# A change to a kernel

A Trainium2 kernel in raw Bass. Each change is traced through the code before it is run; then its result is given, and at the end why.

## The inputs

From the reference program:

~~~python
D_MODEL = 1024
BATCH = 1
SEQ = 1024
DEPTH = 2
GRID_W = 64
CTX_LEN = 256
N_MIXERS = 2
MIXER_MLA = 0
MIXER_CONV = 1
N_HEADS = 8
QK_NOPE = 128
QK_ROPE = 64
V_HEAD = 128
Q_LORA = 256
KV_LORA = 128
CONV_W = 3
D_FF = ((8 * D_MODEL + 3 * 256 - 1) // (3 * 256)) * 256
ROPE_THETA = 10000.0
NORM_EPS = 1e-6
Q_BLOCK = 128
ATTN_SCALE = 1.0 / math.sqrt(QK_NOPE + QK_ROPE)
N_MLA_LAYERS = (DEPTH + N_MIXERS - 1) // N_MIXERS
N_CONV_LAYERS = DEPTH // N_MIXERS
kernel_name = "hybrid_mla_shortconv_dit_block"
_drawn_inputs = setup_inputs
def setup_inputs(seed: int = 0) -> dict:
    key = jax.random.key(seed)
    ks = jax.random.split(key, 24)
    f32 = jnp.float32
    def nrm(k, shape, scale):
        return jax.random.normal(k, shape, f32) * scale
    def gain(k, shape):
        return 1.0 + 0.02 * jax.random.normal(k, shape, f32)
    d = D_MODEL
    return {
        "x": nrm(ks[0], (BATCH, SEQ, d), 1.0),
        "c": nrm(ks[1], (BATCH, d), 1.0),
        "ctx": nrm(ks[2], (BATCH, CTX_LEN, d), 1.0),
        "c_ctx": nrm(ks[3], (d,), 1.0),
        "ada_w": nrm(ks[4], (DEPTH, d, 6 * d), 0.5 * d ** -0.5),
        "ada_b": nrm(ks[5], (DEPTH, 6 * d), 0.02),
        "norm_mix": gain(ks[6], (DEPTH, d)),
        "norm_ffn": gain(ks[7], (DEPTH, d)),
        "mla_w_dq": nrm(ks[8], (N_MLA_LAYERS, d, Q_LORA), d ** -0.5),
        "mla_q_norm": gain(ks[9], (N_MLA_LAYERS, Q_LORA)),
        "mla_w_uq": nrm(ks[10], (N_MLA_LAYERS, Q_LORA, N_HEADS * (QK_NOPE + QK_ROPE)), Q_LORA ** -0.5),
        "mla_w_dkv": nrm(ks[11], (N_MLA_LAYERS, d, KV_LORA + QK_ROPE), d ** -0.5),
        "mla_kv_norm": gain(ks[12], (N_MLA_LAYERS, KV_LORA)),
        "mla_w_ukv": nrm(ks[13], (N_MLA_LAYERS, KV_LORA, N_HEADS * (QK_NOPE + V_HEAD)), KV_LORA ** -0.5),
        "mla_w_o": nrm(ks[14], (N_MLA_LAYERS, N_HEADS * V_HEAD, d), (N_HEADS * V_HEAD) ** -0.5),
        "conv_w_in": nrm(ks[15], (N_CONV_LAYERS, d, 3 * d), d ** -0.5),
        "conv_w": nrm(ks[16], (N_CONV_LAYERS, CONV_W, d), CONV_W ** -0.5),
        "conv_w_out": nrm(ks[17], (N_CONV_LAYERS, d, d), d ** -0.5),
        "ffn_w_gate": nrm(ks[18], (DEPTH, d, D_FF), d ** -0.5),
        "ffn_w_up": nrm(ks[19], (DEPTH, d, D_FF), d ** -0.5),
        "ffn_w_down": nrm(ks[20], (DEPTH, D_FF, d), D_FF ** -0.5),
        "final_norm": gain(ks[21], (d,)),
    }
def setup_inputs(seed=0):
    import zlib
    import numpy as np
    out = dict(_drawn_inputs(seed))
    spreads = {}
    factors = {'ctx': 6.91,
     'norm_mix': 4.946,
     'norm_ffn': 6.331,
     'mla_q_norm': 8.0,
     'mla_kv_norm': 8.0,
     'final_norm': 2.752}
    for name, (base, spread) in spreads.items():
        noise = np.random.default_rng([zlib.crc32(name.encode()), seed]).standard_normal(out[name].shape)
        drawn = base * np.exp(spread * noise) if base else spread * noise
        out[name] = __import__('jax').numpy.asarray(drawn.astype(out[name].dtype))
    for name, factor in factors.items():
        out[name] = (out[name] * factor).astype(out[name].dtype)
    return out
~~~

## The kernel

This version passes the check below. Parts that the changes do not touch are left out, as marked.

~~~python
from collections import defaultdict
from contextlib import ExitStack
import numpy as np
import concourse.bass as bass
from concourse import mybir
F32 = mybir.dt.float32
F32R = mybir.dt.float32r
ALU = mybir.AluOpType
ACT = mybir.ActivationFunctionType
AX_X = mybir.AxisListType.X
P = 128
D = 1024
T = 1024
TC = 256
TK = T + TC
KD = D // P
HT = 512
HEADS = 8
NOPE, ROPE, VH = 128, 64, 128
QL, KVL = 256, 128
QK = QL // P
FF = 2816
FFN_BLOCKS = FF // (2 * P)
CONV_BLOCKS = D // (2 * P)
EPS = 1e-6
SCALE = float(1.0 / np.sqrt(NOPE + ROPE))
KT = TK // P
HW = 2 * P + P + 2 * P
SHIFT1, SCALE1, GATE1, SHIFT2, SCALE2, GATE2 = range(6)
N_PE_MOD = 2 * KD
N_ATT_MOD = 4 * KD
PRO_TILES = 4
W_KV, W_KR, W_Q0, W_Q1 = range(PRO_TILES)
MASK16 = [(p + 16) % 32 for p in range(32)]
COND = 32
SEL_BANK = (4, 5)
def mod_col(layer, group):
    return (layer * 6 + group) * KD
class Counts:
    def __init__(self):
        self.n, self.i, self.per, self.start = defaultdict(int), None, {}, {}
    def add(self, name, k=1):
        self.n[name] += k
    def at(self, name, back=0):
        v = self.n[name] - back
        per = self.per.get(name, 0) if self.i is not None else 0
        return self.i * per + v if per else v
    def enter(self, i, per):
        self.i, self.per, self.start = i, per, dict(self.n)
    def leave(self, passes):
        for name, v in list(self.n.items()):
            rise = v - self.start.get(name, 0)
            assert rise == self.per.get(name, 0), (name, rise)
            self.n[name] = self.start.get(name, 0) + rise * passes
# ... lines 55 to 61 stand in the diff
PARTS_AT = {6: (0,), 7: (1,), 8: (2,), 9: (3,), 0: (4,), 1: (5, 6), 2: (7,), 3: (8,), 4: (9, 10), 5: (11,)}
EXP_AT = {9: 0, 2: 1, 4: 2, 6: 3}
EARLY_PARTS = 4
def group_script(gb, last):
    out = []
    def scores(k):
        group = gb + 2 if k >= 6 else gb + 1
        if last and group > 3:
            return
        for n in PARTS_AT[k]:
            out.append(("S", group, n))
            if n % 3 == 2:
                out.append(("M", group, n // 3))
# ... lines 75 to 83 stand in the diff
                out.append(("X", group, EXP_AT[k]))
        scores(k)
        if k == 0:
# ... lines 87 to 103 stand in the diff
            if k in (0, 4):
                out.append(("F", gb, k // 4))
    return out
def head_parity(gb):
    return 0 if gb % 4 in (1, 2) else 1
def pair_leads(gb):
    return head_parity(gb) == 0
PRE_ITEMS = [("HW", -3, 0), ("UV", -3, 0), ("W", -3, 0), ("R", -3, 0), ("Q", -3, 0)]
FIRST_ITEMS = ([item for n in range(9) for item in
                [("S", 0, n)] + ([("M", 0, n // 3)] if n % 3 == 2 else [])
                + ([("X", 0, n // 3 - 1)] if n % 3 == 0 and n else [])]
               + [("R", -3, 1), ("S", 0, 9), ("S", 0, 10), ("X", 0, 2), ("HW", -1, 0), ("Q", -3, 1), ("S", 0, 11),
                  ("W", -1, 0), ("F", -3, 1), ("M", 0, 3), ("X", 0, 3), ("Q", -1, 0),
                  ("Q", -1, 1)]
               + [("S", 1, 0), ("S", 1, 1), ("S", 1, 2), ("M", 1, 0), ("T", 0, 0), ("X", 1, 0), ("S", 1, 3),
                  ("T", 0, 1)])
QUERY_B_SUM, QUERY_B_ROWS = ("S", 0, 2), ("S", 0, 3)
QUERY_B_DIAG, QUERY_B_LAST = ("M", 0, 0), ("M", 0, 1)
TOK_ORDER = (2, 0, 1)
def ring_items(items):
    return [item for item in items if item[0] in RING_KINDS]
def value_parity(gb):
    return 1 if gb in (0, 3) else 0
J_XA, J_CTX, J_XB, J_QA, J_KVC, J_KVA, J_KVB, J_QB, J_MIX = range(9)
def job_cols(j):
    return TC if j in (J_CTX, J_KVC) else HT
def job_n(j):
    return {J_KVC: KVL, J_KVA: KVL, J_KVB: KVL, J_QA: QL, J_QB: QL}.get(j, D)
def job_banks(j):
    if j in (J_KVB, J_QB):
        return 7, 7
    if j < J_MIX:
        return 6, 7
    if j == J_MIX + 7:
        return 2, 3
    return (0, 1) if j % 2 == 0 else (6, 7)
AFTER = [(mod_col(0, SHIFT2), 2), (mod_col(1, SHIFT1), 3), (mod_col(1, SHIFT2), 4)]
GATES = [mod_col(0, GATE1), mod_col(0, GATE2), mod_col(1, GATE1), mod_col(1, GATE2)]
A, B = 0, 1
def wo_at(n):
    return PRO_TILES + (0, 1, 2, 3, 4, 5, 8, 9)[n]
def f0_at(n):
    return PRO_TILES + (n + 6 if n < 2 else n + 8)
CONV_AT = PRO_TILES + 8 + 6 * FFN_BLOCKS
F1_AT = CONV_AT + 6 + 8 * CONV_BLOCKS - 6
def conv_in_at(n):
    return CONV_AT + n if n < 6 else CONV_AT + 6 + 8 * (n // 6 - 1) + 2 + n % 6
def f1_at(n):
    return F1_AT + n
def pair_tiles(at, blk, f):
    return [("gate", f, at(6 * blk + 2 * f), 2 * f), ("up", f, at(6 * blk + 2 * f + 1), 2 * f + 1)]
def conv_tiles(blk, order):
    slot = {("c", 0): 0, ("x", 0): 1, ("b", 0): 6, ("c", 1): 2, ("x", 1): 3, ("b", 1): 7}
    return [(name, f, conv_in_at(6 * blk + 3 * f + "cxb".index(name)), slot[name, f]) for name, f in order]
def tile_stream():
    out = [(("out", 0, "wo", n), wo_at(n), n) for n in range(HEADS)]
    def block(phase, blk, tiles):
        out.extend(((phase, blk, name, f), at, slot) for name, f, at, slot in tiles)
    block("f0", 0, pair_tiles(f0_at, 0, 0) + pair_tiles(f0_at, 0, 1))
    block("f0", 0, [("down", f, f0_at(4 + f), 4 + f) for f in range(2)])
    for blk in range(CONV_BLOCKS):
        block("conv", blk, [("out", f, CONV_AT + 6 + 8 * blk + f, 4 + f) for f in range(2)])
        if blk < CONV_BLOCKS - 1:
            block("conv", blk + 1,
                  conv_tiles(blk + 1, (("c", 0), ("x", 0), ("c", 1), ("x", 1), ("b", 0), ("b", 1))))
    block("f1", 0, pair_tiles(f1_at, 0, 0) + pair_tiles(f1_at, 0, 1))
    block("f1", 0, [("down", f, f1_at(4 + f), 4 + f) for f in range(2)])
    return out
GATE, UP = 0, 1
WINO = FFN_BLOCKS - 1
KH = KD // 2
PRODUCTS = ((GATE, "A11"), (GATE, "A12"), (UP, "A11"), (UP, "A12"), (GATE, "S2"), (GATE, "S3"), (UP, "S2"),
            (UP, "S3"), (GATE, "S1"), (UP, "S1"), (GATE, "A22"), (UP, "A22"), (GATE, "S4"), (UP, "S4"))
PRODUCTS_END = ((GATE, "A11"), (GATE, "A12"), (UP, "A11"), (UP, "A12"), (GATE, "S2"), (GATE, "S3"), (UP, "S2"),
                (UP, "S3"), (GATE, "A22"), (UP, "A22"), (GATE, "S1"), (UP, "S1"), (GATE, "S4"), (UP, "S4"))
WINO_B = {"A11": "B11", "A12": "B21", "S4": "B22", "A22": "T4", "S1": "T1", "S2": "T2", "S3": "T3"}
SUMS = ("S3", "S1", "S2", "S4")
N_PROD = len(PRODUCTS)
READS = (("C11", GATE), ("C11", UP), ("U2", GATE), ("U3", GATE), ("U2", UP), ("U3", UP), ("U5", GATE), ("C22", GATE),
         ("U5", UP), ("C22", UP), ("C21", GATE), ("C21", UP), ("C12", GATE), ("C12", UP))
# ... lines 184 to 240 left out
QUARTER = (slice(HT, HT + QT), slice(HT + QT, T))
# ... lines 242 to 254 left out
def build(nc, x_t, ctx_t, cc, c_row, ada_pe, ada_rows, vec, consts, rope, head_w, stream, out_t):
# ... lines 256 to 296 left out
    qn_hi, qn_lo = pair("qn", [QK, T], K0 + 20480)
    tab = sb("tab", [2, T], F32, K0 + 36864)
# ... lines 299 to 326 left out
    tok_hi, tok_lo = pair("tok", [KT, P], A0 + 40960)
    olat_hi, olat_lo = pair("olat", [HT], A0 + 51200)
    qa = [pair(f"qa{p}", [T], A0 + 55296 + 12288 * p) for p in range(2)]
    qr = [sb(f"qr{p}", [T], F32R, A0 + 55296 + 12288 * p + 8192) for p in range(2)]
# ... lines 331 to 343 left out
    x = sb("x", [KD, T], F32, K0)
    h = sb("h_hi", [KD, T], F32R, B0), sb("h_lo", [KD, T], F32R, H0 + 2048)
# ... lines 346 to 348 left out
    g_hi, g_lo = pair("g", [2, T], G0)
# ... lines 350 to 357 left out
    zb = [sb(f"zb{f}", [T + 2], F32, X0 + 4096 + 4128 * f) for f in range(2)]
# ... lines 359 to 361 left out
    g_full = [sb("g_full0", [2, T], F32, G0), sb("g_full1", [2, T], F32, G0 + 8192)]
# ... lines 363 to 368 left out
    halves = (slice(0, HT), slice(HT, T))
# ... lines 370 to 428 left out
    HALF = (slice(0, HT), slice(HT, T))
# ... lines 430 to 482 left out
    def _(sp):
# ... lines 484 to 591 left out
        def wino_in(s):
            rows = list(ROWS_OF.get(s, ()))
# ... lines 594 to 610 left out
            for n in ROWS_OF.get(s + 1, ())[:1]:
# ... lines 612 to 642 left out
    def _(pe):
# ... lines 644 to 769 left out
        def ring(kind):
# ... lines 771 to 775 left out
            kinds.append(kind)
# ... lines 777 to 806 left out
        def query_item(kind, k):
            bank = ring(kind)
            if kind == "W":
# ... lines 810 to 814 left out
                turned["W"] = C.n["rd"]
            elif kind == "R":
# ... lines 817 to 819 left out
            else:
                pe.wait_ge(rd, C.at("rd", C.n["rd"] - turned["W"]))
# ... lines 822 to 848 left out
        def item(kind, gb, k, last_pass=False):
            if kind == "S":
                return scores_part(gb, k)
            if kind == "T":
                if k == 0:
                    pe.wait_ge(ex, C.at("ex", C.n["ex"] - tiles_done[gb]))
                bank = ring("T")
# ... lines 856 to 860 left out
            elif kind == "PV":
                if last_pass and gb == 3 and k >= 1 and k <= KD:
# ... lines 863 to 867 left out
                mm3(ps[:, 7, :], (tok_hi, tok_lo), (ALL, k, ALL), (pt_hi, pt_lo),
                    (ALL, (10 * gb + k) % 4, ALL), k == 0, k == KT - 1).then_inc(pv, 1)
# ... lines 870 to 881 left out
            elif kind in ("W", "R", "Q"):
                query_item(kind, k)
        def group(gb, last_pass):
            for kind, group_n, k in group_script(gb, last_pass):
                item(kind, group_n, k, last_pass)
        def enter_groups():
# ... lines 888 to 890 left out
            turned["W"] = 0
        turned["W"] = 0
        pe.wait_ge(bias_set, 1)
        item("W", -3, 0)
# ... lines 895 to 899 left out
        item("R", -3, 0)
        job_sum(J_KVB)
        item("Q", -3, 0)
# ... lines 903 to 909 left out
        for b in TOK_ORDER:
            for t in range(min(4, KT - 4 * b)):
# ... lines 912 to 916 left out
        for entry in FIRST_ITEMS:
            if entry == ("R", -3, 1):
# ... lines 919 to 938 left out
        for gb in range(4):
# ... lines 940 to 970 left out
        def inner(phase, half, turn, order, job_at=()):
# ... lines 972 to 1185 left out
    def _(act):
# ... lines 1187 to 1249 left out
        def ring_out(kind, k, gb, par, group_n):
# ... lines 1251 to 1254 left out
            if kind == "W":
                copy(wa_hi[:].rearrange("p k n -> p (k n)"), ps[:, bank, 0:QK * P]).then_inc(ra, 1)
            elif kind == "Q":
                copy(qa[par][0][:, HALF[k]], ps[:, bank, :]).then_inc(ra, 1)
            elif kind == "R":
# ... lines 1260 to 1264 left out
            elif kind == "T":
# ... lines 1266 to 1278 left out
        def prepare(what, n, half=None):
# ... lines 1280 to 1283 left out
        def head_hi(gb):
            C.add("in_head", 64 if pair_leads(gb) else 16)
            act.wait_ge(in_head, C.at("in_head"))
            used = slice(0, HW if pair_leads(gb) else 3 * P)
# ... lines 1288 to 1297 left out
        def item(kind, gb, k, group_n=0):
# ... lines 1299 to 1306 left out
        def group(gb, last_pass, group_n):
            for kind, turn, k in group_script(gb, last_pass):
                item(kind, turn, k, group_n)
                if kind == "PV":
                    if last_pass and (gb, k) in PREP:
# ... lines 1312 to 1343 left out
        kv_squares(J_KVC, T, 1, 1)
# ... lines 1345 to 1347 left out
        item("W", -3, 0)
# ... lines 1349 to 1355 left out
        item("R", -3, 0)
        job_sqrt(J_KVB)
        item("Q", -3, 0)
# ... lines 1359 to 1363 left out
        for at, b in enumerate(TOK_ORDER):
            n = min(4, KT - 4 * b)
# ... lines 1366 to 1383 left out
        for gb in range(4):
# ... lines 1385 to 1664 left out
    def _(dve):
# ... lines 1666 to 1766 left out
        def ring_lo(kind, k, gb, par):
# ... lines 1768 to 1773 left out
            if kind == "R":
                dve.sem_inc(wait_end, 1)
            if kind == "W":
                lo_part(wa_lo[:].rearrange("p k n -> p (k n)"), ps[:, bank, 0:QK * P],
                        wa_hi[:].rearrange("p k n -> p (k n)")).then_inc(rd, 1)
            elif kind == "R":
                nc.vector.stream_shuffle(qsh[k][:], qsb[k][:], MASK16).then_inc(q_sh, 1)
            elif kind == "T":
# ... lines 1782 to 1787 left out
                C.add("q_rot")
                dve.wait_ge(q_rot, C.at("q_rot"))
            rows = (slice(0, ROPE), slice(ROPE, P))
            full, top, low = qsb[k][rows[par], :], qr[par][rows[par], HALF[k]], qr[par][rows[1 - par], HALF[k]]
            own(nc.vector.tensor_copy(top, full))
            last = lo_part(low, full, top)
            if k == 0 and first:
                last.then_inc(q_first, 1)
            elif k == 0:
                own(last)
            else:
                last.then_inc(q_ready, 1)
        def to_x(d, m, gate):
            half = d % 2
            dve.wait_ge(dn, 8 * d + m + 1)
            if d < 2:
                dve.wait_ge(in_x[m], 16)
            nc.vector.scalar_tensor_tensor(out=x[:, m, HALF[half]], in0=ps[:, out_bank(d, m), :],
                                           scalar=mods[:, gate + m:gate + m + 1], in1=x[:, m, HALF[half]],
                                           op0=ALU.mult, op1=ALU.add).then_inc(xe, 1)
        def low(phase, blk, name, f):
            key = (phase, blk, name, f)
            dst = wo_lo if phase == "out" and f < HEADS // 2 else w_lo
            tile_lo(dst[:, TILE_SLOT[key], :], w_hi[:, TILE_SLOT[key], :], TILE_N[key] % 2)
        def split_head(n, half):
            C.add("o_h")
            dve.wait_ge(o_h, C.at("o_h"))
            at = 1 + 2 * n + half
            lo_part(o_lo[:, at, :], o[:, at, :], o_hi[n // 4, half][:, n % 4, :]).then_inc(gl, 1)
        def prepare(what, n, half=None):
            if what == "wo":
                low("out", 0, "wo", n)
            else:
                split_head(n, half)
        def mods_ready():
            first = slice(N_PE_MOD, N_PE_MOD + N_ATT_MOD - 8)
            dve.wait_ge(mod_out, HEADS // 2 - 1)
            own(nc.vector.tensor_tensor(mods[:, first], mods[:, first], adab[:, first], ALU.add))
            scale_vec(2, mods[:, mod_col(0, SCALE2):mod_col(0, SCALE2) + KD], 1).then_inc(sv_set, 1)
        def head_lo(gb):
            C.add("hw_h")
            dve.wait_ge(hw_h, C.at("hw_h"))
            used = slice(0, HW if pair_leads(gb) else 3 * P)
            lo_part(hw_lo[:, used], hraw[:, used], hw_hi[:, used]).then_inc(hw_l, 1)
        def value_lo(par):
            C.add("uv_h")
            dve.wait_ge(uv_h, C.at("uv_h"))
            lo_part(uv[par][1][:], hraw[:, HW:HW + P], uv[par][0][:]).then_inc(uv_l, 1)
        def row_max(j):
            C.add("s_mm")
            dve.wait_ge(s_mm, C.at("s_mm"))
            own(nc.vector.tensor_reduce(mx_raw[:, j % 2:j % 2 + 1], flat[:, TK * (j % 2):TK * (j % 2 + 1)], AX_X,
                                        ALU.max))
            nc.vector.tensor_scalar(nmax[:, j % 2:j % 2 + 1], mx_raw[:, j % 2:j % 2 + 1], -SCALE, None, ALU.mult)\
                .then_inc(mx, 1)
        def row_inverse(gb):
            C.add("ex", 4)
            dve.wait_ge(ex, C.at("ex"))
            first = 4 * (gb % 2)
            own(nc.vector.reciprocal(rinv[:, first:first + 4], rsum[:, first:first + 4]))
            own(nc.vector.tensor_copy(rinv_hi[:], rinv[:, first:first + 4]))
            nc.vector.tensor_tensor(inv_hi[:], ident[:].unsqueeze(1).broadcast_to([P, 4, P]),
                                    rinv_hi[:].bitcast(F32).unsqueeze(2).broadcast_to([P, 4, P]), ALU.mult)
            own(lo_part(rinv_lo[:], rinv[:, first:first + 4], rinv_hi[:]))
            nc.vector.tensor_tensor(inv_lo[:], ident[:].unsqueeze(1).broadcast_to([P, 4, P]),
                                    rinv_lo[:].unsqueeze(2).broadcast_to([P, 4, P]), ALU.mult).then_inc(ri, 1)
        def value_latent():
            C.add("pv", KT)
            dve.wait_ge(pv, C.at("pv"))
            dve.wait_ge(ra, C.at("ra"))
            C.add("ol_r")
            nc.vector.tensor_tensor(olat[:], ps[:, 7, :], inv_rows[:], ALU.mult).then_inc(ol_r, 1)
        def value_split():
            dve.wait_ge(ol_r, C.at("ol_r"))
            own(nc.vector.tensor_copy(olat_hi[:], olat[:]))
            lo_part(olat_lo[:], olat[:], olat_hi[:]).then_inc(ol_l, 1)
        def item(kind, gb, k):
            if kind == "M":
                row_max(k)
            elif kind == "V":
# ... lines 1868 to 1877 stand in the diff
                value_lo(head_parity(gb))
            elif kind == "F":
                rope_done(k, head_parity(gb), gb == -3)
        def mod_row(gb, k):
            n = 2 * gb + k
            C.add(f"in_mod{k}", 16)
            dve.wait_ge(in_mod[k], C.at(f"in_mod{k}"))
            if n == 0 and (C.i is not None or C.n["mod_out"]):
                dve.wait_ge(mod_out, C.at("mod_out"))
            nc.vector.scalar_tensor_tensor(out=mod_raw[:, k, :], in0=mod_raw[:, k, :], scalar=1.0, in1=row_a[:],
                                           op0=ALU.mult, op1=ALU.mult, accum_out=mod_new[:, n:n + 1])\
                .then_inc(mod_p, 1)
        def group(gb, last_pass):
            for kind, turn, k in group_script(gb, last_pass):
                if kind == "PV":
                    if last_pass and gb >= 2:
                        if gb == 3 and k in MOD_LAST:
                            mod_row(*MOD_LAST[k])
                    elif k in MOD_AT:
                        mod_row(gb, MOD_AT[k])
                    if last_pass and (gb, k) in PREP_LOW:
                        prepare(*PREP_LOW[gb, k])
                    if last_pass and gb == 3 and 2 <= k:
                        to_x(D_OUT, k - 2, GATES[0])
# ... lines 1902 to 1909 stand in the diff
        both = ada_picked(0)
        own(nc.vector.tensor_tensor(mods[:, KD:2 * KD], both[:, 0, :], adab[:, KD:2 * KD], ALU.add))
        scale_vec(1, mods[:, KD:2 * KD], 0).then_inc(sv_set, 1)
        own(nc.vector.tensor_tensor(ctx_mod[:, KD:2 * KD], both[:, 1, :], adab[:, KD:2 * KD], ALU.add))
        scale_vec(0, ctx_mod[:, KD:2 * KD], 0).then_inc(sv_ctx, 1)
        dve.wait_ge(sv_set, 1)
        scaled_lows("lat", W_Q0, PRO_TILES)
        scaled_lows("lat", W_KV, W_Q0)
        lows("ctx", 0, KD)
        by_rstd(tmp[0][:], 0, J_XA, 1).then_inc(q_t, 1)
        dve.wait_ge(sv_ctx, 1)
        scaled_lows("ctx", W_KV, W_Q0)
        by_rstd(tmp[1][:], 1, J_XA, 2).then_inc(q_t, 1)
        ada_row_out(1, 5)
        job_diag(J_CTX)
        lows("b", 0, 4)
        both = ada_picked(1)
        own(nc.vector.tensor_tensor(cond[:, :, 0], both[:, 0, :], adab[:, 0:KD], ALU.add))
        nc.vector.tensor_tensor(cond[:, :, 1], both[:, 1, :], adab[:, 0:KD], ALU.add).then_inc(shift_set, 1)
        lows("b", 4, KD)
        dve.wait_ge(pj, 4)
        by_rstd(kvf[:, T:TK], 2, J_CTX, 3).then_inc(kv_t, 1)
        by_rstd(rsb[0][:, 0:TC], 3, J_CTX, 4).then_inc(kr_t, 1)
        item("HW", -3, 0)
        item("UV", -3, 0)
        own(nc.vector.memset(olat_hi[:].bitcast(F32), 0.0))
        nc.vector.memset(olat_lo[:].bitcast(F32), 0.0).then_inc(ol_l, 1)
        for t in uv[1]:
            own(nc.vector.memset(t[:].bitcast(F32), 0.0))
        by_rstd(kvf[:, 0:HT], 0, J_XA, 5).then_inc(kv_t, 1)
        dve.wait_ge(bias_sel, 1)
        nc.vector.tensor_copy(bias_sb[:].rearrange("p n j -> p (n j)"),
                              ps[:, SEL_BANK[1], 0:2 * PRO_TILES]).then_inc(bias_set, 1)
        dve.wait_ge(bias_set, 1)
        job_diag(J_XB)
        keys_in(0, 3, J_CTX, 4, 1)
        keys_out(0, T, TC)
        job_diag(J_QA)
        keys_in(1, 1, J_XA, 6, 0)
        item("W", -3, 0)
        job_diag(J_KVC)
        queries(J_QA, 0)
        by_rstd(kvf[:, HT:T], 2, J_XB, 7).then_inc(kv_t, 1)
        job_diag(J_KVA)
        latents(J_KVC, T, 1)
        keys_out(1, 0, HT)
        keys_in(2, 3, J_XB, 8, 0)
        job_diag(J_KVB)
        latents(J_KVA, 0, 0)
        item("R", -3, 0)
        dve.wait_ge(in_tab, 16)
        own(nc.vector.tensor_tensor(rsb[0][:], rsb[0][:], tab[:, 0, HALF[B]], ALU.mult))
        own(nc.vector.tensor_tensor(rsh[0][:], rsh[0][:], tab[:, 1, HALF[B]], ALU.mult))
        own(nc.vector.tensor_tensor(rsb[0][:], rsb[0][:], rsh[0][:], ALU.add))
        item("Q", -3, 0)
        latents(J_KVB, HT, 0)
        keys_out(2, HT, HT)
        nc.vector.memset(mx_raw[:], 0.0).then_inc(ol_r, 1)
        C.n["ol_r"] = 1
        C.n["pv"] = 4
        item("F", -3, 0)
        by_rstd(tmp[0][:], 3, J_XB, 9).then_inc(q_t, 1)
        by_rstd(tmp[1][:], 4, J_XB, 10).then_inc(q_t, 1)
        for at, b in enumerate(TOK_ORDER):
            n = min(4, KT - 4 * b)
            dve.wait_ge(tok_h, at + 1)
            lo_part(tok_lo[:, 4 * b:4 * b + n, :].rearrange("p k n -> p (k n)"), ps[:, 5 + b, 0:n * P],
                    tok_hi[:, 4 * b:4 * b + n, :].rearrange("p k n -> p (k n)")).then_inc(tok_done, 1)
        own(nc.vector.tensor_copy(ones_r[:], ones[:]))
        for entry in FIRST_ITEMS:
            item(*entry)
            if entry == QUERY_B_DIAG:
                job_diag(J_QB)
                queries_scaled()
            if entry == QUERY_B_LAST:
                queries_split()
        dve.wait_ge(silu_done, 2)
        passes = HEADS // 2 - 1
        with dve.Fori(0, passes) as i:
            C.enter(i, {"ra": RING_PASS, "s_mm": 16, "ex": 16, "hw_h": 2, "uv_h": 2, "q_rot": 2, "pv": 40, "ol_r": 4,
# ... lines 1990 to 1994 left out
        for gb in range(4):
# ... lines 1996 to 2088 left out
        def part(s, what, mat):
            dve.wait_ge(prod, product_n(s, mat, READ_OF[what]) + 1)
            at = product_bank(s, mat, READ_OF[what])
            f, cols = CORNER_F.get(what), HALF[CORNER_HALF.get(what, 0)]
# ... lines 2093 to 2120 left out
        def row_f_at(s, n):
            for row in ROWS_OF.get(s, ())[n:n + 1]:
# ... lines 2123 to 2450 left out
    def _(pool):
# ... lines 2452 to 2472 left out
        def group(gb, last_pass):
            for kind, _, k in group_script(gb, last_pass):
                if kind == "R":
                    rotate_queries(k)
        rotate_queries(0)
        for kind, _, k in FIRST_ITEMS:
            if kind == "R":
# ... lines 2480 to 2486 left out
        for gb in range(4):
# ... lines 2488 to 2511 left out
def kernel(x, c, ctx, c_ctx, ada_w, ada_b, norm_mix, norm_ffn, mla_w_dq, mla_q_norm, mla_w_uq, mla_w_dkv,
# ... lines 2513 to 2521 left out
    def per_feature(a):
        return np.asarray(a).reshape(-1, P).T
# ... lines 2524 to 2555 left out
    token = np.arange(T)
# ... lines 2557 to 2562 left out
    arrays = {
        "x_t": np.asarray(x)[0].T, "ctx_t": np.asarray(ctx)[0].T, "cc": cc, "c_row": np.asarray(c)[0],
        "ada_pe": cols(ada_w[0][:, :2 * D]), "ada_rows": np.concatenate([rows(ada_w[0][:, 2 * D:].T), rows(ada_w[1].T)]),
# ... lines 2566 to 2570 left out
    out_t = nc.dram_tensor("out_t", (D, T), F32, kind="ExternalOutput").ap()
    build(nc, *aps, out_t)
    result = run_bass_kernel_spmd(nc, [arrays], core_ids=[0]).results[0]["out_t"]
    return np.ascontiguousarray(result.T)[None]
~~~

## The check

Each version is built for the chip and then run in the instruction-level simulator with its race detector on. The run must end, and the outputs must be finite and agree with the reference within bounds. A version can fail by a data race, a semaphore race, a deadlock, NaN or inf, wrong values, a read of memory that it has not written, or a refusal by the build. The simulator fills memory that was never written with NaN and refuses most reads of bytes that still belong to an earlier tile.

## Change 1, to the kernel above

~~~diff
--- before.py
+++ after.py
@@ -55,7 +55,8 @@
         self.i = None
 RING_KINDS = ("T", "OH", "B", "W", "R", "Q")
 SPLIT_KINDS = {"T", "W", "Q"}
-QUERY_STAGE = (("W", 0), ("R", 0), ("R", 1), ("Q", 0), ("Q", 1))
+LEAD_AT = {3: (("W", 0), ("R", 0)), 5: (("R", 1),), 7: (("Q", 0),), 9: (("Q", 1),)}
+FOLLOW_AT = {3: (("W", 0),), 7: (("Q", 0),), 9: (("Q", 1),)}
 NORM_AT = {4: 0, 8: 1, 12: 2}
 MOD_AT = {5: 0, 7: 1}
 MOD_LAST = {1: (2, 0), 3: (2, 1), 5: (3, 0), 7: (3, 1)}
@@ -75,9 +76,10 @@
     for k in range(KT):
         if k > 0:
             out.append(("PV", gb, k))
-        group, at = (gb, k + 2) if k + 2 < KT else (gb + 1, k + 2 - KT)
-        if not (last and group > 3):
-            out.append(("T", group, at))
+        for n in (k + 2, k + 3) if k % 2 == 0 else ():
+            group, at = (gb, n) if n < KT else (gb + 1, n - KT)
+            if not (last and group > 3):
+                out.append(("T", group, at))
         if k in EXP_AT:
             group = gb + 2 if k == 9 else gb + 1
             if not (last and group > 3):
@@ -87,17 +89,15 @@
             out.append(("PV", gb, 0))
         if k == 1:
             out.append(("OH", gb, 0))
-        if k == 4:
+        if k == 5:
             out.append(("B", gb, 0))
         if k == 2:
             out.append(("V", gb, 0))
         if gb % 2 == 1 and not last:
             if k == 1:
                 out.append(("HW", gb, 0))
-            if 4 <= k <= 8:
-                kind, half = QUERY_STAGE[k - 4]
-                if kind != "R" or pair_leads(gb):
-                    out.append((kind, gb, half))
+            for kind, half in (LEAD_AT if pair_leads(gb) else FOLLOW_AT).get(k, ()):
+                out.append((kind, gb, half))
         if gb % 2 == 0 and not (last and gb == 2):
             if k == 3:
                 out.append(("UV", gb, 0))
@@ -1868,10 +1868,9 @@
                 row_inverse(gb)
             elif kind == "PV" and k == KT - 1:
                 value_latent()
+                value_split()
             elif kind in RING_KINDS:
                 ring_lo(kind, k, gb, head_parity(gb))
-                if kind == "T" and k == 1 and gb > 0:
-                    value_split()
             elif kind == "HW":
                 head_lo(gb)
             elif kind == "UV":
@@ -1902,8 +1901,6 @@
                     if last_pass and (gb, k) == (3, 1):
                         mods_ready()
                 item(kind, turn, k)
-                if last_pass and (kind, gb, k) == ("PV", 3, KT - 1):
-                    value_split()
         lows("a", 0, KD)
         job_diag(J_XA)
         ada_row_out(0, 3)
~~~

### Trace

1. The hunks, in order.
- `QUERY_STAGE` becomes `LEAD_AT` and `FOLLOW_AT`: the step in the group at which W, R and Q are issued.
- T items are issued two at a time at even k. This touches the ring banks, the four `pt` slots, and `ra`, `rd` and `pv`.
- B moves from k=4 to k=5 (`inv_rows`).
- W/R/Q are placed from the new dictionaries (`wa`, `qsb`, `qa`).
- DVE `value_split` moves from T(·,1) to directly after `value_latent`. The separate final call in the last pass is removed (`olat_hi/lo`, `ol_r`, `ol_l`).

2. T count. Old: step k issues T k+2, so ten per group. New: k=0 gives T2,T3; k=2 gives T4,T5; k=4 gives T6,T7; k=6 gives T8,T9; k=8 gives T0,T1 of gb+1. That is ten again. `FIRST_ITEMS` still supplies T(0,0) and T(0,1). In the last pass gb=3 drops the pair at k=8, as the old code dropped its last two. Every tile is produced once.

3. Query count. gb=1 leads because `head_parity(1)` is 0: W, R0, R1, Q0, Q1 make five. gb=3 follows: W, Q0, Q1 make three. The old filter gave the same five and three. Ring items per pass are 40 T, 4 OH, 4 B and 8 query items, 56 in all. The total is even and unchanged, so `RING_PASS` and the bank parity still fit the loop.

4. Are the `pt` slots overwritten too early? PV reads slot `(10 * gb + k) % 4`. At k=2, T4 reuses PV0's slot and T5 reuses PV1's; both PVs precede them in the script. At k=8, T(gb+1,0) is index 10gb+10, reusing PV6, and T(gb+1,1) reuses PV7. The tight case is k=0, where T3 is index 10gb+3 and reuses 10gb-1, PV9 of the previous group; the old T2 there needed only PV8. The `pv` wait of the ACT copy is in the left-out lines 1266-1278. DVE's `C.n["pv"] = 4` shows four increments made before the first PV. That fits a count raised once per T, which demands exactly the PV four indices back, whatever the script position. The needed PV is always earlier on PE, so such a wait can be met. The hidden wait itself remains unconfirmed.

5. Does a PV read a tile not yet made? PV k needs T k. PV2 and PV3 use T2 and T3 from k=0; PV8 and PV9 use T8 and T9 from k=6; PV0 and PV1 use the pair at the previous k=8. Each PV comes after its T on PE, and its DVE low part never waits for a later PE item. The `rd` wait of PV is left out. In the old order a varying number of W and Q items lay between a T and its PV, so an exact fixed distance could not have served.

6. The loop seam. `ring` depends on the previous kinds. Before the loop the last two ring items are T, T. At the end of gb=3 the new order is T0, T1 at k=8, then Q1 at k=9. The last two are T and Q, both in `SPLIT_KINDS`, so a two-back wait on `rd` has the same distance on trip 0 and on later trips. If the position of T(0,1) is carried from before the loop, a later trip waits for one more `rd`, namely Q1's, which DVE supplies without further PE work. That is stricter, not looser. After the last pass the tail is T8, T9 against the old T8, T9.

7. Is X or T out of step? T(gb+1,0) and T(gb+1,1) at k=8 need the exponentials of gb+1; `EXP_AT` gives its tile 3 at k=6 and its tile 0 at the previous k=9. X(gb+2,0) at k=9 follows the last T of gb, which now ends at k=6 instead of 7. This closes with more margin.

8. `value_split`. For gb=0..2, and for gb=3 inside the loop, the old split ran at T(gb+1,1) in step 9, right after PV9. Now it runs inside the PV9 item. In the last pass gb=3 the old extra call ran just after `item`; the new one is inside it, so there is still one call, and the `ol_l` total is unchanged. `value_split` waits on `ol_r` at the count that `value_latent` just added, so its read of `olat` is ordered. `olat_hi` was last read by OH at k=1; `value_latent` waits for PV9, and the Trainium skill's TensorE page says matmuls start and complete in program order, so OH is finished.

9. Can `value_latent` deadlock? Its wait `C.at("ra")` now includes T(gb+1,1). ACT copies that tile after PV7's slot is free, and PE issued it at k=8, before PV9. DVE's own low parts for T0 and T1 also precede PV9. No cycle forms.

10. B at k=5. V at k=2 writes `inv_hi/lo`, B reads them at k=5, and ACT fills `inv_rows` before the `ra` wait at PV9. The next V writes `inv_hi` after DVE's PV9 wait, hence after B. The write of `inv_rows` follows the previous group's `value_latent` through DVE's later T items and the ring's `rd` wait.

11. Earlier W and R. HW is at k=1 and W at k=3 of the same group. R0 at k=3 overwrites `qsb[0]`, which F reads at gb=0, k=0; R1 at k=5 overwrites `qsb[1]`, read at gb=0, k=4. R0's bank was last used by T5 of gb=1, whose `rd` comes from DVE after both F items. R1 follows B, and its two-back item is T7, also after F. The `qsb` reads are therefore over before PE issues R.

12. Q at k=7 and 9. Q of gb=1 writes `qa[0]`, whose last reader is S of group 1 during gb=0. Its next reader is group 4, starting at gb=2, k=6. For gb=3, `qa[1]` was last read at gb=2, k=5 and is next read at gb=0, k=6. The W result is awaited through `turned["W"]`, set at W itself, so the wider spacing does not spoil it.

13. Weighing. Counts, parity, split kinds and buffer lifetimes all agree in the printed lines. The riskiest access is the T3 copy into PV9's slot at k=0; the four initial `pv` counts point to a per-tile wait that covers it, though that line is left out. The forecast is a pass.

Verdict before the run: it passes the check (chance of passing: 80 in 100).

### Result

The version passed the check. It also gave the right result on a Trainium2 chip.

## Why change 1 passed

A near version read memory that it had not written, or went out of bounds:

~~~text
RuntimeError: Attempt to read data for sbuf tensor olat_139 (id: 96) accessed memory that's potentially conflicting with
  - bias_row_115 (line 260, 
~~~

From that version to this one:

~~~diff
--- before.py
+++ after.py
@@ -1869,8 +1869,7 @@
             elif kind == "PV" and k == KT - 1:
                 value_latent()
+                value_split()
             elif kind in RING_KINDS:
                 ring_lo(kind, k, gb, head_parity(gb))
-                if kind == "T" and k == 1 and gb > 0:
-                    value_split()
             elif kind == "HW":
                 head_lo(gb)
@@ -1903,6 +1902,4 @@
                         mods_ready()
                 item(kind, turn, k)
-                if last_pass and (kind, gb, k) == ("PV", 3, KT - 1):
-                    value_split()
         lows("a", 0, KD)
         job_diag(J_XA)
~~~

The easiest place to break was the split of the value latent. In the old script T(gb+1,1) came at k=9, after `("PV", gb, 9)`, so a split hung on `kind == "T" and k == 1 and gb > 0` followed `value_latent()`. The new `for n in (k + 2, k + 3) if k % 2 == 0 else ()` puts that T at k=8, before PV 9.

The near version differs in where `value_split` is called. There, at gb=0, k=8 of the first trip, the split ran before any `value_latent()`. Its `dve.wait_ge(ol_r, C.at("ol_r"))` asked only for the count of 1 already given by `nc.vector.memset(mx_raw[:], 0.0).then_inc(ol_r, 1)`. It then read `olat`, which nothing had written. Of the `olat` tensors the prologue clears only `olat_hi` and `olat_lo`. The message names a read of `olat_139` conflicting with `bias_row_115`, an earlier tensor; the exact instruction is likely the `tensor_copy(olat_hi[:], olat[:])`.

The passing version calls `value_split()` right after `value_latent()`, whose `C.add("ol_r")` raises the awaited count to the one its write posts. The separate last-pass call goes, because the PV item now covers it. The rule comes from the code: a wait orders a read after its producer only if its count includes an increment posted by the producer or after it.

The trace in hindsight. Step 8 decides: it sees that `value_split` waits on `ol_r` "at the count that `value_latent` just added". It records the old place, "at T(gb+1,1) in step 9", but does not say that moving this T to k=8 made the split's move necessary. Step 13 therefore names another riskiest access, the T3 copy into PV9's slot.

Step 4 guesses a count raised once per T, because that wait is left out. Steps 5, 6, 10 and 11 lean on the unprinted `rd` waits, and step 9 on where the `ra` count is raised. The pass shows no fault there in this run, without proving the guessed counts.

To carry over. When script items are reordered, check every side action hung on one item's kind and index: its producer must still come first, and its wait must count an increment posted by that producer or after it, not an earlier seed.
